# A change to a kernel

A Trainium2 kernel in raw Bass. Each change is traced through the code before it is run; then its result is given, and at the end why.

## The inputs

From the reference program:

~~~python
D_MODEL = 1024
BATCH = 1
SEQ = 512
DEPTH = 2
CHUNK = 64
Q_BLOCK = 128
N_MIXERS = 2
FOX_HEADS = 16
FOX_HEAD_DIM = D_MODEL // FOX_HEADS
HGRN_EXPAND = 128
HGRN_HEADS = D_MODEL // HGRN_EXPAND
HGRN_HEAD_DIM = HGRN_EXPAND
D_FF = -(-8 * D_MODEL // (3 * 256)) * 256
N_FOX = (DEPTH + 1) // 2
N_HGRN = DEPTH // 2
EPS = 1e-6
NORM_EPS = 1e-6
SB_HEADS = 8
SB_HEAD_DIM = 64
SB_WIDTH = SB_HEADS * SB_HEAD_DIM
POOL_WINDOWS = (2, 4, 8, 16)
POOL_GROUPS = len(POOL_WINDOWS)
POOL_WIDTH = D_MODEL - SB_WIDTH
POOL_GROUP_DIM = POOL_WIDTH // POOL_GROUPS
EVEN_IN_WIDTH = 3 * SB_WIDTH + POOL_WIDTH
EVEN_MIX_WIDTH = SB_WIDTH + POOL_WIDTH
GLA_HEADS = 4
GLA_KEY_WIDTH = D_MODEL // 2
GLA_VALUE_WIDTH = D_MODEL
GLA_KEY_DIM = GLA_KEY_WIDTH // GLA_HEADS
GLA_VALUE_DIM = GLA_VALUE_WIDTH // GLA_HEADS
GLA_GATE_RANK = 16
GLA_TAU = 16.0
ODD_IN_WIDTH = 2 * GLA_KEY_WIDTH + 2 * GLA_VALUE_WIDTH + GLA_GATE_RANK
FFN_HIDDEN = 2816
CONV_WIDTH = 3
N_EVEN = (DEPTH + 1) // 2
def setup_inputs(seed=0):
    out = dict(first_inputs(seed))
    for name, value in second_inputs(seed + 1).items():
        if name != "x":
            out[name + "_2"] = value
    return out
def setup_inputs(seed=0):
    import zlib
    import numpy as np
    out = dict(_drawn_inputs(seed))
    spreads = {}
    factors = {'hgrn_gnorm': 4.157,
     'mix_norm_even_2': 6.95,
     'sb_q_gain_2': 8.0,
     'sb_k_gain_2': 8.0,
     'mix_norm_odd_2': 5.328,
     'gla_b_a_2': 32.794,
     'gla_o_gain_2': 24.482,
     'ffn_norm_2': 5.411,
     'ffn_conv_b_2': 8.0}
    for name, (base, spread) in spreads.items():
        noise = np.random.default_rng([zlib.crc32(name.encode()), seed]).standard_normal(out[name].shape)
        drawn = base * np.exp(spread * noise) if base else spread * noise
        out[name] = __import__('jax').numpy.asarray(drawn.astype(out[name].dtype))
    for name, factor in factors.items():
        out[name] = (out[name] * factor).astype(out[name].dtype)
    return out
~~~

## The kernel

This version passes the check below. Parts that the changes do not touch are left out, as marked.

~~~python
from contextlib import ExitStack, contextmanager
import concourse.bass as bass
import numpy as np
from concourse import mybir
F32 = mybir.dt.float32
F32R = mybir.dt.float32r
U32 = mybir.dt.uint32
ACT = mybir.ActivationFunctionType
ALU = mybir.AluOpType
AX_X = mybir.AxisListType.X
P = 128
T = 512
TT = T // P
D = 1024
DT = D // P
FF = 2816
FT = FF // P
IN_UNIT = DT * P
# ... lines 19 to 21 left out
EPS = 1e-6
# ... lines 23 to 27 left out
SB_DIM = 64
# ... lines 29 to 53 left out
COL, _at = {}, 0
# ... lines 55 to 60 left out
    COL[_name] = _at
    _at += _n
N_COLS = _at
# ... lines 64 to 67 left out
PRE_SUM = [0, 2, 4, 6, 8, 9, 10, 11]
# ... lines 69 to 71 left out
def means_at(q):
    return q + 1 + min((q + 1) // 2, len(POST_SUM))
# ... lines 74 to 76 left out
MEAN_BANK = [3, 3, 3, 3, 7, 3, 7, 3]
VALUE_BANK = {0: (0, 4), 2: (0, 4), 4: (4,), 6: (4, 0)}
def build(nc, io, stop=8):
# ... lines 80 to 85 left out
    with ExitStack() as ctx:
        sems = {}
        SHARED = {
# ... lines 89 to 92 left out
            "gla_low": ("fx_logit", 1), "gla_gate_hi": ("fx_gate_hi", 1), "gla_gate": ("fx_gate", 2),
            "gla_min": ("fx_setup", 7), "gla_abs": ("fx_ls", 3),
        }
        def sem(name):
            name = SHARED.get(name, (name,))[0]
            if name not in sems:
                sems[name] = ctx.enter_context(nc.semaphore(name))
            return sems[name]
# ... lines 101 to 116 left out
        x_hi = fixed("x_hi", [P, DT, T], F32R)
        x_lo = fixed("x_lo", [P, DT, T], F32R)
# ... lines 119 to 123 left out
        cols = fixed("cols", [P, N_COLS])
        ident = fixed("ident", [P, P])
        ones = fixed("ones", [P, P])
        at_sq = place[0]
        sq = fixed("sq", [P, 2, T])
        sq_sum = fixed("sq_sum", [P, T])
        ln_ms = fixed("ln_ms", [P, T])
# ... lines 131 to 137 stand in the diff
        class Region:
            def __init__(self, tag):
                self.tag, self.at = tag, arena
            def take(self, name, shape, dt=F32, at=None):
                size = 4 * int(np.prod(shape[1:]))
                offset = self.at if at is None else at
                if at is None:
                    self.at += (size + 31) // 32 * 32
                    assert self.at <= arena_end, (self.tag, name, self.at - arena_end)
                t = nc.alloc_sbuf_tensor_at(f"{self.tag}_{name}", shape, dt, offset=offset)
                return t
        ps = [ctx.enter_context(nc.psum_tensor(f"bank{i}", [P, T], F32)) for i in range(8)]
# ... lines 150 to 163 left out
        def convert_act(act, slot, u, size):
            act.wait_ge(sem(f"raw_ready{slot % 2}"), 8 * (u - slot % 2) + 16)
            act.wait_ge(sem("unit_used"), u + 1)
            nc.scalar.activation(w_hi[:, slot, 0:size], raw[:, slot % 2, 0:size], ACT.Copy).then_inc(sem("hi_ready"), 1)
        def convert_dve(dve, slot, u, size):
            dve.wait_ge(sem("hi_ready"), u + 1)
            nc.vector.tensor_tensor(w_lo[:, slot, 0:size], raw[:, slot % 2, 0:size],
                                    w_hi[:, slot, 0:size].bitcast(F32), ALU.subtract).then_inc(sem("split_ready"), 1)
# ... lines 172 to 185 left out
        def mm3(out, w, x, first, last):
            nc.tensor.matmul(out, w[0], x[0], start=first, stop=False)
            nc.tensor.matmul(out, w[0], x[1], start=False, stop=False)
            return nc.tensor.matmul(out, w[1], x[0], start=False, stop=last)
        def pe_unit_k(slot, bank, ks):
            for k in ks:
                ins = mm3(ps[bank][:], [w[:, slot, k * P:(k + 1) * P] for w in (w_hi, w_lo)],
# ... lines 193 to 283 left out
        def pe_token_group(pe, s, name, b, bank, second):
            def product(k, tt, w_part, x_part, first, last, half=None):
                w = (w_hi, w_lo)[w_part][:, k // 2, 0:IN_UNIT].rearrange("p (n k x) -> p n k x", n=2, k=2)[:, :, k % 2, :]
                return nc.tensor.matmul(ps[bank + tt][:].rearrange("p (n x) -> p n x", n=2),
                                        (x_hi, x_lo)[x_part][:, k, tt * P:(tt + 1) * P], w, start=first, stop=last)
            pe_group(pe, s, u_of(name) + 4 * b, second, product, True)
        def pe_feature_group(pe, s, name, bank, second):
            def product(k, n, w_part, x_part, first, last, half=slice(0, T)):
                at = 256 * n + P * (k % 2)
                return nc.tensor.matmul(ps[bank + n][:, half], (w_hi, w_lo)[w_part][:, k // 2, at:at + P],
                                        (x_hi, x_lo)[x_part][:, k, half], start=first, stop=last)
# ... lines 295 to 299 left out
        def add_before(dve, s, i):
# ... lines 301 to 304 left out
                dve.wait_ge(sem("pre_added"), 7 * s + i - 1)
            so_far = sq[:, 0, :] if i == 1 else sq_sum[:]
            nc.vector.tensor_tensor(sq_sum[:], so_far, sq[:, i % 2, :], ALU.add).then_inc(sem("pre_added"), 1)
        def pe_means_before(pe, s):
            bank = MEAN_BANK[s]
            pe.wait_ge(sem("pre_added"), 7 * s + 7)
# ... lines 311 to 321 stand in the diff
            nc.scalar.activation(sq[:, i % 2, :], src, ACT.Square).then_inc(sem("post_square"), 1)
        def add_after(dve, s, i):
            if not 1 <= i <= DT - 2:
                return
            dve.wait_ge(sem("post_square"), DT * s + i + 1)
            if i >= 2:
                dve.wait_ge(sem("post_added"), 6 * s + i - 1)
            so_far = sq[:, 0, :] if i == 1 else sq_sum[:]
            nc.vector.tensor_tensor(sq_sum[:], so_far, sq[:, i % 2, :], ALU.add).then_inc(sem("post_added"), 1)
        POST_BANKS = ((1, 2), (7, 6)) * 2
        LAST_BANKS = ((3, 0), (2, 3)) * 2
        def pe_means_half(pe, s):
            pe.wait_ge(sem("post_added"), 6 * s + 6)
            pe.wait_ge(sem("y_ready"), DT * s + DT - 1)
            for bank, half in zip(POST_BANKS[s], HALVES):
                nc.tensor.matmul(ps[bank][:, half], ones[:], sq_sum[:, half], start=True, stop=False)
            pe.wait_ge(sem("post_half"), s + 1)
            nc.tensor.matmul(ps[POST_BANKS[s][0]][:, HALVES[0]], ones[:], sq[:, (DT - 1) % 2, HALVES[0]],
                             start=False, stop=True).then_inc(sem("ms_ready"), 1)
        def pe_means_after(pe, s):
            pe.wait_ge(sem("post_square"), DT * s + DT)
            nc.tensor.matmul(ps[POST_BANKS[s][1]][:, HALVES[1]], ones[:], sq[:, (DT - 1) % 2, HALVES[1]],
                             start=False, stop=True).then_inc(sem("ms_ready"), 1)
        def act_rstd(act, q, bank, cols_of=slice(0, T), before=0):
            count = means_at(q) - before
            act.wait_ge(sem("ms_ready"), count)
# ... lines 348 to 360 stand in the diff
        FIRST_COLS = 8 * DT
        def first_part(t, k):
            return t[:, 0, 0:IN_UNIT].rearrange("p (n k x) -> p n k x", n=2, k=2)[:, :, k, :]
        def first_hi(k):
            return nc.scalar.activation(first_part(w_hi, k), first_part(raw, k), ACT.Copy)
        def first_lo(k):
            return nc.vector.tensor_tensor(first_part(w_lo, k), first_part(raw, k), first_part(w_hi, k).bitcast(F32), ALU.subtract)
        def gained_half(s, i, half):
            g = PRE_GAIN[s] + i
            return nc.scalar.activation(x_hi[:, i, half], h[:, i, half], ACT.Copy, scale=cols[:, g:g + 1])
# ... lines 371 to 373 left out
        def low_half(i, s, half):
            g = PRE_GAIN[s] + i
            return nc.vector.scalar_tensor_tensor(x_lo[:, i, half], h[:, i, half], cols[:, g:g + 1],
                                                  x_hi[:, i, half].bitcast(F32), ALU.mult, ALU.subtract)
        def gained_lo(dve, s, i):
            g = PRE_GAIN[s] + i
            dve.wait_ge(sem("xt_hi"), DT * s + i + 1)
            nc.vector.scalar_tensor_tensor(x_lo[:, i, :], h[:, i, :], cols[:, g:g + 1], x_hi[:, i, :].bitcast(F32),
                                           ALU.mult, ALU.subtract).then_inc(sem("xt_ready"), 1)
        def act_enter(act, s, values=None, middle=None):
            unit = u_of(FIRST[s])
            conv = lambda e: convert_act(act, e % 4, unit + e, IN_UNIT)
# ... lines 386 to 421 left out
                for tt in (2, 3):
                    group_done(act, FIRST[s], 0, tt)
                    act_value(values(0, tt), ps[VALUE_BANK[s][0] + tt], None, "v_raw")
            conv(6)
            conv(7)
# ... lines 427 to 433 stand in the diff
            for tt in (2, 3):
                act.wait_ge(sem("v_raw"), s + tt - 1)
                out = values(0, tt)
                nc.scalar.activation(out, out, ACT.Copy, scale=rstd_col[:, tt:tt + 1]).then_inc(sem("tokens_out"), 1)
            if middle is not None:
                middle()
            for k in range(DT):
                act.wait_ge(sem("xn_ready"), DT * (s // 2) + k + 1)
                nc.scalar.activation(x_hi[:, k, :], xn[:, k, :], ACT.Copy).then_inc(sem("xhi_ready"), 1)
# ... lines 443 to 450 left out
        def act_value(out, bank, tt, done):
            src = bank[:].rearrange("p (a b) -> p a b", a=out.shape[1])
            if tt is None:
                nc.scalar.activation(out, src, ACT.Copy).then_inc(sem(done), 1)
            else:
                nc.scalar.activation(out, src, ACT.Copy, scale=rstd_col[:, tt:tt + 1]).then_inc(sem(done), 1)
        def dve_enter(dve, s, middle=None, second=None):
            unit = u_of(FIRST[s])
            split = lambda e: convert_dve(dve, e % 4, unit + e, IN_UNIT)
# ... lines 460 to 473 left out
            elif s <= 4:
# ... lines 475 to 477 left out
                def scaled(i, half=slice(0, T)):
                    nc.vector.tensor_tensor(y[:, i, half], y[:, i, half], rstd[:, half], ALU.mult).then_inc(sem("post_ready"), 1)
                def added(i, half=slice(0, T)):
                    return nc.vector.tensor_tensor(h[:, i, half], h[:, i, half], y[:, i, half], ALU.add)
                def low(n, i):
# ... lines 483 to 488 left out
                for n in (0, 1):
                    dve.wait_ge(sem("rstd_ready"), means_at(POST_SUM[r]) - 1 + n)
                    for i in range(HALF_TILES):
# ... lines 492 to 494 left out
                        if i:
                            low(n, i - 1)
                        elif n:
                            low(0, HALF_TILES - 1)
# ... lines 499 to 501 left out
                low(1, HALF_TILES - 1)
# ... lines 503 to 511 left out
                    add_before(dve, s, i)
            else:
                for e in range(3, 6):
                    split(e)
            split(6)
# ... lines 517 to 525 stand in the diff
                else:
                    dve.wait_ge(sem("x_used"), 4 * (s // 2) + k // 2 + 1)
                g = PRE_GAIN[s] + k
                nc.vector.scalar_tensor_tensor(xn[:, k, :], h[:, k, :], cols[:, g:g + 1], rstd[:], ALU.mult,
                                               ALU.mult).then_inc(sem("xn_ready"), 1)
            normal(0)
            for k in range(DT):
# ... lines 533 to 537 left out
                nc.vector.tensor_tensor(x_lo[:, k, :], xn[:, k, :], x_hi[:, k, :].bitcast(F32),
                                        ALU.subtract).then_inc(sem("x_ready"), 1)
# ... lines 540 to 548 left out
        def last_act(act, s, u):
# ... lines 550 to 553 left out
            def copied(n, done):
                nc.scalar.activation(y[:, i, HALVES[n]], ps[LAST_BANKS[s][n]][:, HALVES[n]], ACT.Copy,
                                     scale=cols[:, g:g + 1]).then_inc(sem(done), 1)
# ... lines 557 to 570 left out
        def tile_act(act, s, i, bank, u):
            if s < 4 and i == DT - 1:
                last_act(act, s, u)
            elif s < 4:
# ... lines 575 to 577 left out
                nc.scalar.activation(y[:, i, :], ps[bank][:], ACT.Copy, scale=cols[:, g:g + 1]).then_inc(sem("y_ready"), 1)
# ... lines 579 to 582 left out
        def tile_dve(dve, s, i, bank, u):
# ... lines 584 to 590 left out
            nc.vector.tensor_tensor(h[:, i, :], h[:, i, :], ps[bank][:], ALU.add).then_inc(sem("h_ready"), 1)
# ... lines 592 to 602 left out
        def pe_ffn(pe, s):
# ... lines 604 to 607 left out
            def up_body(j, u, last):
                for c in range(4):
# ... lines 610 to 613 left out
                    elif c == 3:
                        pe.wait_ge(sem("ln_ready"), means_at(PRE_SUM[s]))
# ... lines 616 to 691 left out
        def act_ffn(act, s):
            f = s // 2
            act_enter(act, s)
            def up_body(j, u, last):
                for p in range(2):
# ... lines 697 to 704 left out
                    else:
                        m = FT * (f - 2) + ft
                        cb = COL[f"conv{f - 2}"]
                        for half, buf in enumerate((silu[:, p, :], conv_g[:])):
# ... lines 709 to 711 left out
                            nc.scalar.activation(buf, ps[up_bank(j, 2 * p + half)][:], ACT.Identity,
                                                 bias=cols[:, bass.ds(cb + 6 * FT + idx, 1)],
                                                 scale=cols[:, bass.ds(cb + 4 * FT + idx, 1)]).then_inc(sem("tap_ready"), 1)
# ... lines 715 to 720 left out
                    nc.scalar.activation(a_hi[:, ft, :], gated[:, p, :], ACT.Copy).then_inc(sem("ahi_ready"), 1)
# ... lines 722 to 730 left out
        def dve_ffn(dve, s):
            f = s // 2
            dve_enter(dve, s)
            dve.wait_ge(sem("rstd_ready"), means_at(PRE_SUM[s]))
            def low_part(ft, p):
                dve.wait_ge(sem("ahi_ready"), FT * f + ft + 1)
                nc.vector.tensor_tensor(a_lo[:, ft, :], gated[:, p, :], a_hi[:, ft, :].bitcast(F32),
                                        ALU.subtract).then_inc(sem("a_ready"), 1)
            def up_body(j, u, last):
                for p in range(2):
# ... lines 741 to 743 left out
                    def scale(half):
# ... lines 745 to 749 left out
                        nc.vector.tensor_tensor(bank[:], bank[:], rstd[:], ALU.mult).then_inc(sem("scaled"), 1)
                    def taps(half, buf):
# ... lines 752 to 755 left out
                        nc.vector.scalar_tensor_tensor(buf[:, 1:T], bank[:, 0:T - 1],
                                                       cols[:, bass.ds(cb + 2 * FT + idx, 1)], buf[:, 1:T],
                                                       ALU.mult, ALU.add).then_inc(sem("tap1_ready"), 1)
                        dve.wait_ge(sem("tap1_ready"), 2 * m + half + 1)
                        nc.vector.scalar_tensor_tensor(buf[:, 2:T], bank[:, 0:T - 2],
                                                       cols[:, bass.ds(cb + idx, 1)], buf[:, 2:T],
                                                       ALU.mult, ALU.add).then_inc(sem("conv_ready"), 1)
# ... lines 763 to 845 left out
        def dve_ahead_only(dve, name, lo=0, hi=None):
# ... lines 847 to 920 left out
        def values_pe(v, pt, bank=7):
# ... lines 922 to 1004 left out
        def act_fox(act):
            def gate_split():
                act.wait_ge(sem("cols_loaded"), 32)
                act.wait_ge(sem("gate_loaded"), 16)
                nc.scalar.activation(sixteens(gate_hi), gate_eight(), ACT.Copy).then_inc(sem("fx_gate_hi"), 1)
# ... lines 1010 to 1013 left out
            nc.scalar.activation(g_abs[:], ps[3][:], ACT.Abs, bias=b).then_inc(sem("fx_ls"), 1)
            act.wait_ge(sem("fx_ls"), 1)
            nc.scalar.activation(g_exp[:], g_abs[:], ACT.Exp, scale=-1.0).then_inc(sem("fx_ls"), 1)
            act.wait_ge(sem("fx_ls"), 2)
            nc.scalar.activation(g_abs[:], g_exp[:], ACT.Ln, bias=1.0).then_inc(sem("fx_ls"), 1)
# ... lines 1019 to 1024 left out
            def query(m):
                used(act, u0 + 2 * m)
                nc.scalar.activation(q_hi[:], ps[0][:], ACT.Copy, scale=0.125).then_inc(sem("fx_qh"), 1)
            def key(m):
                used(act, u0 + 2 * m + 1)
                nc.scalar.activation(k_hi[:], ps[1][:], ACT.Copy).then_inc(sem("fx_kh"), 1)
# ... lines 1031 to 1035 left out
            def turned(m, hd):
                wait(act, "fx_turned", 2 * m + hd + 1)
                for bank, at, n, to in FOX_PT_PARTS[hd]:
                    nc.scalar.activation(fpt[hd][:, to:to + n], ps[bank][:, at:at + n], ACT.Copy).then_inc(sem("fx_pt"), 1)
            def output(m):
                wait(act, "fx_pv", m + 1)
                nc.scalar.activation(mix_hi[:, m, :], ps[7][:], ACT.Copy).then_inc(sem("fx_outh"), 1)
# ... lines 1043 to 1060 left out
        def dve_fox(dve):
# ... lines 1062 to 1068 left out
            def gate_split():
                dve.wait_ge(sem("cols_loaded"), 32)
                dve.wait_ge(sem("fx_gate_hi"), 1)
                nc.vector.tensor_tensor(sixteens(gate_lo), gate_eight(), sixteens(gate_hi).bitcast(F32),
                                        ALU.subtract).then_inc(sem("fx_gate"), 2)
# ... lines 1074 to 1083 left out
                nc.vector.tensor_reduce(c_sel[:], odd, AX_X, ALU.add).then_inc(sem("fx_zero"), 1)
# ... lines 1085 to 1137 left out
            def normalise(m, hd):
# ... lines 1139 to 1141 left out
                for qt in range(TT):
                    sl = cols_of(qt)
# ... lines 1144 to 1171 left out
        def pool_fox(pool):
            for a in range(0, P, 16):
                rows, of = slice(a, a + 16), slice(a // 32 * 32, a // 32 * 32 + 16)
                for to, at, n in ((0, COL["fox_b"], 1), (1, COL["onehot"], FOX_HEADS)):
                    pool.dma_start(c_cols[rows, to:to + n], io["cols"][of, at:at + n], allow_slow_non_contiguous=True).then_inc(sem("fx_rows"), 16)
# ... lines 1177 to 1242 left out
        def pe_hgrn(pe):
# ... lines 1244 to 1262 left out
            def near(m):
                wait(pe, "hg_pr", 6 * m + 6)
                wait(pe, "hg_acc", 4 * m)
                for tt in range(TT):
                    sl = slice(tt * P, (tt + 1) * P)
# ... lines 1268 to 1280 left out
            def output(b):
# ... lines 1282 to 1286 left out
                for tt in range(TT):
                    sl = slice(tt * P, (tt + 1) * P)
# ... lines 1289 to 1362 left out
        def act_hgrn(act):
# ... lines 1364 to 1374 left out
            for p in range(HEADS + 3):
                m, b, o = p - 1, p - 2, p - 3
                proj, lev, out, norm = p < HEADS, 0 <= m < HEADS, 0 <= b < HEADS, 0 <= o < HEADS
                def level(l):
# ... lines 1379 to 1381 left out
                    elif lev:
# ... lines 1383 to 1385 left out
                        for tt in range(TT):
                            mid = tt * P + 63
                            nc.scalar.activation(lv[0][:, tt * P:mid + 1], hb[:, tt * P:mid + 1], ACT.Exp,
                                                 bias=hb[:, mid:mid + 1], scale=-1.0)
                        wait(act, "hg_neg", m + 1)
                        for tt in range(TT):
                            sl = slice(tt * P + 64, (tt + 1) * P)
# ... lines 1393 to 1435 left out
                def decayed():
                    if lev:
                        wait(act, "hg_kdt", m)
                        for tt in range(TT):
                            sl = slice(tt * P, (tt + 1) * P)
# ... lines 1441 to 1500 left out
        def dve_hgrn(dve):
# ... lines 1502 to 1529 left out
            def take(head, l):
                sc = scs[head % 2][:]
                wait(dve, "hg_acc", 4 * head + l - 1)
                if l == 4:
                    nc.vector.copy_predicated(tiles(sc), lv_mask[:, 3:4, :].to_broadcast([P, TT, P]),
                                              tiles(ps[6][:])).then_inc(sem("hg_acc"), 1)
                    return
                bank = ps[2 + l // 2][:, 256 * (l % 2):256 * (l % 2) + 256]
                y_ = 64 >> l
                out = sc.rearrange("p (t g x y) -> p t g x y", t=TT, x=2, y=y_)[:, :, :, 1, :]
                mask = lv_mask[:, l - 1:l, :].rearrange("p o (g x y) -> p o g x y", x=2, y=y_)[:, :, :, 1, :]
                nc.vector.copy_predicated(out, mask.to_broadcast([P, TT, 64 // y_, y_]),
                                          bank.rearrange("p (t g y) -> p t g y", t=TT, y=y_)).then_inc(sem("hg_acc"), 1)
            for p in range(HEADS + 3):
# ... lines 1544 to 1584 left out
                def states():
                    if out:
# ... lines 1587 to 1590 left out
                        for c in (1, 2):
                            wait(dve, "hg_st", 3 * b + c)
                            nc.vector.scalar_tensor_tensor(st[:, c, :], st[:, c - 1, :], decs[b % 2][:, c:c + 1],
                                                           ps[5][:, c * P:(c + 1) * P], ALU.mult, ALU.add).then_inc(sem("hg_st"), 1)
                def normed():
                    if norm:
                        wait(dve, "hg_rstd", 2 * o + 2)
                        g = COL["hgrn_norm"]
                        nc.vector.scalar_tensor_tensor(ho, ps[7][:], cols[:, g:g + 1], hr, ALU.mult, ALU.mult).then_inc(sem("hg_on"), 1)
# ... lines 1600 to 1611 left out
                if proj:
# ... lines 1613 to 1638 left out
                    nc.vector.tensor_scalar(hk[p % 2][:], sg1, lbt[:, 8, p:p + 1], lbt[:, 7, p:p + 1],
                                            ALU.mult, ALU.add).then_inc(sem("hg_k"), 1)
# ... lines 1641 to 1643 left out
                    nc.vector.tensor_tensor_scan(hb[:], scan_mask[:], sg0, 0.0, ALU.mult, ALU.add).then_inc(sem("hg_b"), 1)
# ... lines 1645 to 1664 left out
        def pool_hgrn(pool):
            used(pool, u_of("hgrn_v") - 1)
            nc.gpsimd.dma_start(lv_mask[:], io["lv_mask"]).then_inc(sem("hg_consts"), 16)
            nc.gpsimd.dma_start(scan_mask[:], io["scan_mask"]).then_inc(sem("hg_consts"), 16)
            for m in range(HEADS):
                wait(pool, "hg_b", m + 1)
                for l in range(1, LEVELS):
# ... lines 1672 to 1675 left out
                    nc.gpsimd.tensor_tensor(d_[:, :, 0, :], middle, b_[:, :, 0, :], ALU.subtract).then_inc(sem("hg_d"), 1)
                wait(pool, "hg_lv", 5 * m)
                v = lambda t: t.rearrange("p (g x) -> p g x", x=8)
                nc.gpsimd.tensor_tensor(v(near_q[:]), v(hb[:]), v(hb[:])[:, :, 3:4].to_broadcast([P, T // 8, 8]),
                                        ALU.subtract).then_inc(sem("hg_d"), 1)
# ... lines 1681 to 1828 left out
        def act_sb(act):
# ... lines 1830 to 1832 left out
            def raw_out(n, unit, bank):
# ... lines 1834 to 1837 left out
                nc.scalar.activation(qk_of(n)[:], ps[bank][:], ACT.Copy).then_inc(sem("sb_raw"), 1)
            def norm_ln(n):
                wait(act, "sb_ms", n + 1)
                nc.scalar.activation(factors[n], ps[NORM_BANK[n]][:], ACT.Ln, bias=SB_DIM * EPS if n % 2 == 0 else EPS,
                                     scale=1.0 if n % 2 == 0 else 1.0 / SB_DIM).then_inc(sem("sb_ln"), 1)
            def norm_exp(n):
                wait(act, "sb_ln", n + 1)
                nc.scalar.activation(factors[n], factors[n], ACT.Exp, scale=-0.5).then_inc(sem("sb_rstd"), 1)
            def pool_input(g, unit, bank):
                used(act, unit)
                nc.scalar.activation(px[:, g, :], ps[bank][:], ACT.Copy).then_inc(sem("sb_px"), 1)
# ... lines 1849 to 1857 left out
            def turned(m, hd):
                wait(act, "sb_turned", 2 * m + hd + 1)
                for bank, at, n, to in PT_PARTS[hd]:
                    nc.scalar.activation(s_fail[hd][:, to:to + n], ps[bank][:, at:at + n], ACT.Copy).then_inc(sem("sb_pt"), 1)
            def output(m):
                wait(act, "sb_pv", m + 1)
                nc.scalar.activation(mix_hi[:, m, :], ps[SB_VALUES[m]][:], ACT.Copy).then_inc(sem("sb_outh"), 1)
            def pool_scaled(n):
# ... lines 1866 to 1869 left out
                nc.scalar.activation(B[2], ps[1][:], ACT.Copy, scale=cols[:, c:c + 1]).then_inc(sem("sb_pscaled"), 1)
                wait(act, "sb_pscaled", n + 1)
                nc.scalar.activation(mix_hi[:, 4 + g, :], B[2], ACT.Copy).then_inc(sem("sb_phi"), 1)
# ... lines 1873 to 1942 left out
        def dve_sb(dve):
# ... lines 1944 to 1955 left out
            def pool_window(n):
# ... lines 1957 to 1964 left out
                for r in range(g + 1):
# ... lines 1966 to 1968 left out
                    nc.vector.tensor_tensor(dst[:, sh:T], src[:, sh:T], src[:, 0:T - sh], ALU.add).then_inc(sem("sb_window"), 1)
# ... lines 1970 to 1975 left out
                nc.vector.tensor_tensor(px[:, g, 0:16], dst[:, 0:16], px[:, g, 0:16], ALU.subtract).then_inc(sem("sb_pooled"), 1)
            def pool_low(n):
                g = POOL_ORDER[n]
                wait(dve, "sb_phi", n + 1)
                nc.vector.tensor_tensor(mix_lo[:, 4 + g, :], B[2], mix_hi[:, 4 + g, :].bitcast(F32),
                                        ALU.subtract).then_inc(sem("sb_pool_out"), 1)
# ... lines 1982 to 1988 left out
            def remaining(m, heads=(0, 1)):
                for g, (hd, tiles, _) in enumerate(SB_GROUPS):
# ... lines 1991 to 1994 left out
                    for qt in tiles:
                        n = P * (qt + 1)
                        rev = s_fail[hd][:, cols_of(qt)][:, ::-1]
                        nc.vector.tensor_tensor_scan(rev, rev, s_zero[:, 0:n], 1.0, ALU.mult, ALU.add).then_inc(sem("sb_cum"), 1)
# ... lines 1999 to 2005 left out
            def output(m):
                wait(dve, "sb_outh", m + 1)
                nc.vector.tensor_tensor(mix_lo[:, m, :], ps[SB_VALUES[m]][:], mix_hi[:, m, :].bitcast(F32),
                                        ALU.subtract).then_inc(sem("sb_out"), 1)
            for n in range(4):
                group_done(dve, "sb_qk", 0, n)
                nc.vector.tensor_tensor(qk_of(n)[:], ps[n][:], rstd[:], ALU.mult).then_inc(sem("sb_scaled"), 1)
# ... lines 2013 to 2044 left out
        def pool_sb(pool):
            used(pool, u_of("sb_v") - 1)
            for part, (to, of) in enumerate(((ROWS, ROWS), (ROWS, ROWS[::-1]))):
                for i, name in enumerate(("ident", "negmask_strict")):
                    if part:
                        for a, b in zip(to, of):
                            nc.gpsimd.dma_start(s_mask_raw[a, 2 + i, :], io[name][b, :]).then_inc(sem("sb_consts"), 16)
                    else:
                        nc.gpsimd.dma_start(s_mask_raw[:, i, :], io[name]).then_inc(sem("sb_consts"), 16)
            for dst, name in ((s_block, "block_ones"), (p_inv, "pool_inv"), (pool_w, "pool_w")):
                nc.gpsimd.dma_start(dst[:], io[name]).then_inc(sem("sb_consts"), 16)
# ... lines 2056 to 2066 left out
        gst = ga.take("st", [P, NCH, 2 * P])
        ga.at = at_st + 24 * 1024
        gdec = ga.take("dec", [P, NCH])
        g_ssq = ga.take("ssq", [P, TT])
        g_rs = ga.take("rs", [P, TT])
        g_tokens = (2, 7)
# ... lines 2073 to 2084 stand in the diff
            wait(pe, "gla_gate", 1)
# ... lines 2086 to 2099 stand in the diff
            pe.wait_ge(sem("gates_out"), 14)
            wait(pe, "gla_min", 4)
            u0 = u_of("gla_qk")
            def out_ready(e, k):
                wait(e, "gla_out", k + 1)
            def part(c, ks):
# ... lines 2106 to 2127 left out
            def turn_back(o):
                wait(pe, "gla_scaled", TT * o + TT)
                for vt in range(2):
                    for t in range(TT):
                        ins = nc.tensor.transpose(ps[g_tokens[vt]][:, t * P:(t + 1) * P], g_on[:, t, vt * P:(vt + 1) * P], ident[:])
# ... lines 2133 to 2164 left out
            part(0, [4, 5])
            turn_back(3)
            part(1, [4, 5])
            part(2, [4, 5])
            part(3, [0, 1, 2, 3, 4, 5])
            pe_out(pe, 6, "gla_out", out_ready, GLA_OUT)
# ... lines 2171 to 2177 stand in the diff
            def decays():
                for i in range(4):
                    wait(act, "gla_logit", 4)
                    c = COL["gla_b"] + i
                    nc.scalar.activation(g_ls[:, i, :], ps[4 + i][:], ACT.Abs, bias=cols[:, c:c + 1]).then_inc(sem("gla_abs"), 1)
                wait(act, "gla_abs", 4)
                nc.scalar.activation(g_ls[:], g_ls[:], ACT.Exp, scale=-1.0).then_inc(sem("gla_exp"), 1)
                wait(act, "gla_exp", 1)
                nc.scalar.activation(g_ls[:], g_ls[:], ACT.Ln, bias=1.0).then_inc(sem("gla_ln"), 1)
            act_gates(act, "gla_r", ggate, decays)
            u0, u_out = u_of("gla_qk"), u_of("gla_out")
            for p in range(GLA_HEADS + 2):
                m, o = p - 1, p - 2
                proj, mix, norm = p < GLA_HEADS, 0 <= m < GLA_HEADS, 0 <= o < GLA_HEADS
                if mix:
                    wait(act, "gla_kdt", m + 1)
                    wait(act, "gla_ds", 8 * m)
                    nc.scalar.activation(gkd[:], ps[6][:].rearrange("p (t c) -> p t c", t=TT), ACT.Copy).then_inc(sem("gla_kdh"), 1)
# ... lines 2196 to 2199 left out
                if norm:
                    for vt in range(2):
                        wait(act, "gla_on", 2 * o + vt + 1)
                        nc.scalar.activation(mix_hi[:, 2 * o + vt, :], B[2 + vt], ACT.Copy).then_inc(sem("gla_outh"), 1)
                if mix and not proj:
                    ahead(convert_act, act, "gla_out", 1, u_out + 1, False)
                if proj:
                    used(act, u0 + 2 * p)
                    wait(act, "gla_o", 8 * (p - 1))
                    nc.scalar.activation(gqs[p % 2][:], ps[0][:], ACT.Copy, scale=float(P) ** -0.5).then_inc(sem("gla_q"), 1)
                    ahead(convert_act, act, "gla_qk", 2 * (p % 2) + 1, u0 + 2 * p + 1, p >= GLA_HEADS - 2)
                    wait(act, "gla_diff", p + 1)
                    nc.scalar.activation(B[0], B[1], ACT.Exp, scale=1.0 / GLA_TAU).then_inc(sem("gla_decay"), 1)
                    wait(act, "gla_st", 8 * p)
                    nc.scalar.activation(gdec[:], gcum[:, p, :].rearrange("p (g x) -> p g x", x=CHUNK)[:, :, CHUNK - 1],
                                         ACT.Exp, scale=1.0 / GLA_TAU).then_inc(sem("gla_dec"), 1)
                if mix:
# ... lines 2217 to 2222 left out
                    nc.scalar.activation(g_rs[:], g_ssq[:], ACT.Ln, bias=EPS, scale=1.0 / 256).then_inc(sem("gla_rstd"), 1)
                    wait(act, "gla_rstd", 2 * m + 1)
                    nc.scalar.activation(g_rs[:], g_rs[:], ACT.Exp, scale=-0.5).then_inc(sem("gla_rstd"), 1)
                    wait(act, "gla_rstd", 2 * m + 2)
                    for t in range(TT):
                        nc.scalar.activation(g_on[:, t, :], ps[g_tokens[t // 2]][:, (t % 2) * 256:(t % 2 + 1) * 256], ACT.Copy,
                                             scale=g_rs[:, t:t + 1]).then_inc(sem("gla_scaled"), 1)
            act_out(act, 6, "gla_out", GLA_OUT)
# ... lines 2231 to 2237 stand in the diff
                wait(dve, "gla_abs", i + 1)
                c = COL["gla_b"] + i
                nc.vector.tensor_scalar(gcum[:, i, :], ps[4 + i][:], cols[:, c:c + 1], 0.0, ALU.add, ALU.min).then_inc(sem("gla_min"), 1)
            dve_ahead_only(dve, "gla_r", 1, 2)
            wait(dve, "gla_min", 4)
            wait(dve, "gla_ln", 1)
            for i in range(4):
                nc.vector.tensor_tensor(g_ls[:, i, :], gcum[:, i, :], g_ls[:, i, :], ALU.subtract).then_inc(sem("gla_la"), 1)
            dve_ahead_only(dve, "gla_r", 2, 3)
            for i in range(4):
                wait(dve, "gla_la", i + 1)
                nc.vector.tensor_tensor_scan(gcum[:, i, :], g_scan[:], g_ls[:, i, :], 0.0, ALU.mult, ALU.add).then_inc(sem("gla_cum"), 1)
# ... lines 2250 to 2254 left out
            for p in range(GLA_HEADS + 2):
# ... lines 2256 to 2261 left out
                def normed():
                    for vt in range(2):
                        wait(dve, "gla_back", 2 * o + vt + 1)
                        wait(dve, "gla_out", 2 * (o - 1) + vt + 1)
                        g = COL["gla_norm"] + vt
                        nc.vector.scalar_tensor_tensor(B[2 + vt], ps[g_tokens[vt]][:], cols[:, g:g + 1], ggate[:, 2 * o + vt, :],
# ... lines 2268 to 2270 left out
                if mix:
                    wait(dve, "gla_dec", m + 1)
                    for c in range(NCH):
# ... lines 2274 to 2279 left out
                        else:
                            wait(dve, "gla_st", 8 * m + c)
                            nc.vector.scalar_tensor_tensor(gst[:, c, :], gst[:, c - 1, :], gdec[:, c:c + 1], ds_, ALU.mult,
                                                           ALU.add).then_inc(sem("gla_st"), 1)
                if norm and proj:
                    normed()
                if proj:
# ... lines 2287 to 2289 left out
                    nc.vector.tensor_tensor(v(B[1]), cum[:, :, CHUNK - 1:CHUNK].to_broadcast([P, NCH, CHUNK]), cum,
                                            ALU.subtract).then_inc(sem("gla_diff"), 1)
                if norm:
                    for vt in range(2):
                        wait(dve, "gla_outh", 2 * o + vt + 1)
                        nc.vector.tensor_tensor(mix_lo[:, 2 * o + vt, :], B[2 + vt], mix_hi[:, 2 * o + vt, :].bitcast(F32),
                                                ALU.subtract).then_inc(sem("gla_out"), 1)
# ... lines 2297 to 2302 left out
                    nc.vector.tensor_tensor(B[1], ps[1][:], B[0], ALU.mult).then_inc(sem("gla_kd"), 1)
            dve_out(dve, 6, "gla_out", GLA_OUT)
        def pool_gla(pool):
            used(pool, u_of("gla_v") - 1)
            nc.gpsimd.dma_start(g_scan[:], io["scan_mask"]).then_inc(sem("gla_consts"), 16)
            gate_columns = io["gla_gate"].rearrange("p (k c) -> p k c", k=DT)[:, :, 0:32]
# ... lines 2309 to 2315 stand in the diff
        block = ctx.enter_context(nc.Block())
        TOKEN_PHASES = ("fox_v", "hgrn_v", "sb_v", "gla_v")
        def token_unit(sp, src, b, c, slot):
            at = (c % 2) * 512
            w = src[4 * b + c // 2:4 * b + 4:2, :, at:at + 512].rearrange("n p x -> p n x")
            return sp.dma_start(raw[:, slot, 0:IN_UNIT].rearrange("p (n x) -> p n x", n=2), w)
# ... lines 2322 to 2324 left out
        def feature_unit(sp, src, c, slot):
            w = src[0:4, :, 256 * c:256 * (c + 1)].rearrange("n p x -> p n x")
            return sp.dma_start(raw[:, slot, 0:IN_UNIT].rearrange("p (n x) -> p n x", n=4), w)
        @block.sync
        def _(sp):
            def fetch(name, i):
# ... lines 2331 to 2334 left out
                src = io["w_" + name] if name != "sb_mix" else io[MIXED[i][0]][MIXED[i][1]]
# ... lines 2336 to 2344 left out
            def tile(i):
                sp.dma_start(h[:, i, :], io["x"][i]).then_inc(sem(f"h_loaded{i}"), 16)
            first = io["w_fox_v"][0:4:2, :, 0:512].rearrange("n p x -> p n x")
            for k, done in enumerate(("first_raw", "raw_ready0")):
                at = slice(256 * k, 256 * k + 256)
                if k:
                    sp.wait_ge(sem("first_raw"), 16)
                sp.dma_start(raw[:, 0, 0:IN_UNIT].rearrange("p (n x) -> p n x", n=2)[:, :, at],
                             first[:, :, at]).then_inc(sem(done), 16)
                if k == 0:
                    sp.dma_start(cols[:, 0:FIRST_COLS], io["cols"][:, 0:FIRST_COLS]).then_inc(sem("cols_loaded"), 16)
# ... lines 2356 to 2366 left out
            sp.dma_start(cols[:, FIRST_COLS:N_COLS], io["cols"][:, FIRST_COLS:]).then_inc(sem("cols_loaded"), 16)
            for dst, name in ((ones[:], "ones"), (ident[:], "ident"), (f_mask[:], "negmask")):
                sp.dma_start(dst, io[name]).then_inc(sem("consts_loaded"), 16)
            sp.dma_start(gate_raw[:], io["fox_gate"]).then_inc(sem("gate_loaded"), 16)
            for name in order:
# ... lines 2372 to 2379 left out
                def loaded(j):
                    for slot in range(2):
                        i = 2 * j + slot
                        sp.wait_ge(sem("split_ready"), ph.first + i - 1)
                        sp.dma_start(raw[:, slot, 0:ph.size], io["w_" + name][i]).then_inc(sem(f"raw_ready{slot}"), 16)
                repeat(sp, plain // 2, ph.count // 2, loaded)
            for i in range(DT):
                sp.wait_ge(sem("h_ready"), 8 * (stop - 1) + i + 1)
                sp.dma_start(io["out"][i], h[:, i, :]).then_inc(sem("out_stored"), 16)
# ... lines 2389 to 2495 left out
def program(nc, arrays, stop=8):
    io = {n: nc.dram_tensor(f"in_{n}", a.shape, mybir.dt.from_np(a.dtype), kind="ExternalInput").ap()
          for n, a in arrays.items()}
    io["out"] = nc.dram_tensor("out_h", (DT, P, T), F32, kind="ExternalOutput").ap()
# ... lines 2500 to 2508 left out
~~~

## The check

Each version is built for the chip and then run in the instruction-level simulator with its race detector on. The run must end, and the outputs must be finite and agree with the reference within bounds. A version can fail by a data race, a semaphore race, a deadlock, NaN or inf, wrong values, a read of memory that it has not written, or a refusal by the build. The simulator fills memory that was never written with NaN and refuses most reads of bytes that still belong to an earlier tile. The race detector takes semaphore waits and drains, with what follows from them, as order. Queue order serves between TensorE's matmuls and transposes, except in the row-tile case below; on another engine it does not order a compute instruction's write after an earlier compute instruction's read, whatever the distance. It also counts as data races, when nothing orders them, two engines on one PSUM bank and 32-partition quadrant, reads included; two matmuls from different row tiles of one tiling mode into one bank and quadrant; and two Pool instructions in which different Q7 cores both read or both write the same 16 partitions, the cores being counted from each operand's start partition. A wait on an engine's compute instruction covers its earlier compute instructions. Most reads of SBUF or PSUM bytes last written under another tensor's name are refused, padding included.

## Change 1, to the kernel above

~~~diff
--- before.py
+++ after.py
@@ -131,7 +131,6 @@
         rstd = fixed("rstd", [P, T])
         gated = fixed("gated", [P, 2, T], at=at_sq)
         silu = fixed("silu", [P, 2, T], at=at_sq + 8 * T)
-        ln_col = cols[:, COL["ln_col"]:COL["ln_col"] + TT]
         rstd_col = cols[:, COL["rstd_col"]:COL["rstd_col"] + TT]
         arena = (place[0] + LINE - 1) // LINE * LINE
         arena_end = nc.sbuf_usable_end
@@ -311,11 +310,6 @@
             if s % 2 == 0:
                 pe.wait_ge(sem("v_raw"), s + 2)
             nc.tensor.matmul(ps[bank][:], ones[:], sq_sum[:], start=True, stop=True).then_inc(sem("ms_ready"), 1)
-            if s % 2 == 0:
-                for tt in range(TT):
-                    ins = nc.tensor.matmul(ps[bank - 1][:, tt:tt + 1], sq_sum[:, tt * P:(tt + 1) * P], ones[:, 0:1],
-                                           start=True, stop=True)
-                ins.then_inc(sem("col_ms"), 1)
         def square_after(act, s, i, src):
             if i >= 2:
                 act.wait_ge(sem("post_added"), 6 * s + max(1, i - 2))
@@ -348,13 +342,11 @@
             nc.scalar.activation(ln_ms[:, cols_of], ps[bank][:, cols_of], ACT.Ln, bias=EPS, scale=1.0 / D).then_inc(sem("ln_ready"), 1)
             act.wait_ge(sem("ln_ready"), count)
             nc.scalar.activation(rstd[:, cols_of], ln_ms[:, cols_of], ACT.Exp, scale=-0.5).then_inc(sem("rstd_ready"), 1)
-        def act_rstd_columns(act, s):
-            n = s // 2 + 1
-            act.wait_ge(sem("col_ms"), n)
-            nc.scalar.activation(ln_col, ps[MEAN_BANK[s] - 1][:, 0:TT], ACT.Ln, bias=EPS, scale=1.0 / D).then_inc(sem("col_ln"), 1)
-            act.wait_ge(sem("col_ln"), n)
-            nc.scalar.activation(rstd_col, ln_col, ACT.Exp, scale=-0.5).then_inc(sem("col_rstd"), 1)
-            act.wait_ge(sem("col_rstd"), n)
+        def dve_rstd_columns(s):
+            for tt in range(TT):
+                sl = slice(tt * P, (tt + 1) * P)
+                nc.vector.tensor_tensor_reduce(ln_ms[:, sl], rstd[:, sl], ident[:], 1.0, 0.0, ALU.mult, ALU.add,
+                                               rstd_col[:, tt:tt + 1]).then_inc(sem("col_rstd"), 1)
         def gained_hi(act, s, i):
             g = PRE_GAIN[s] + i
             nc.scalar.activation(x_hi[:, i, :], h[:, i, :], ACT.Copy, scale=cols[:, g:g + 1]).then_inc(sem("xt_hi"), 1)
@@ -427,7 +419,7 @@
             act_rstd(act, PRE_SUM[s], MEAN_BANK[s])
             if s % 2:
                 return
-            act_rstd_columns(act, s)
+            act.wait_ge(sem("col_rstd"), TT * (s // 2 + 1))
             for tt in (0, 1):
                 group_done(act, FIRST[s], 0, tt)
                 act_value(values(0, tt), ps[VALUE_BANK[s][0] + tt], tt, "tokens_out")
@@ -517,9 +509,10 @@
             split(7)
             if s % 2:
                 return
+            dve.wait_ge(sem("rstd_ready"), means_at(PRE_SUM[s]))
+            dve_rstd_columns(s)
             if middle is not None:
                 middle()
-            dve.wait_ge(sem("rstd_ready"), means_at(PRE_SUM[s]))
             def normal(k):
                 if k % 2:
                     used(dve, unit + 4 + k // 2)
@@ -2073,12 +2066,13 @@
         G = Region("gla_setup"); G.at = at_st
         g_raw = G.take("raw", [P, IN_UNIT])
         g_hi = G.take("hi", [P, IN_UNIT], F32R)
-        g_lo = G.take("lo", [P, IN_UNIT], F32R)
         a_low = G.take("a_low", [P, T])
         w_a2 = G.take("w_a2", [P, T])
         g_scan = G.take("scan_mask", [P, T])
         assert G.at <= at_st + 24 * 1024
-        GLA_CONSTS = 16 * 9
+        GLA_CONSTS = 16 * 13
+        def gate_pairs(t):
+            return t[:].rearrange("p (g o c) -> p g o c", o=2, c=16)
         def pe_gla(pe):
             pe_token_group(pe, 6, "gla_v", 0, 4, False)
             pe_token_group(pe, 6, "gla_v", 1, 0, True)
@@ -2086,14 +2080,14 @@
             pe.wait_ge(sem("tokens_out"), 24)
             for k in range(DT):
                 pe.wait_ge(sem("x_ready"), DT * 3 + k + 1)
-                ins = mm3(ps[7][:], [x[:, k * P:(k + 1) * P] for x in (g_hi, g_lo)], [x_hi[:, k, :], x_lo[:, k, :]],
-                          k == 0, k == DT - 1)
+                nc.tensor.matmul(ps[7][:], g_hi[:, k * P:(k + 1) * P], x_hi[:, k, :], start=k == 0, stop=False)
+                ins = nc.tensor.matmul(ps[7][:], g_hi[:, k * P:(k + 1) * P], x_lo[:, k, :], start=False, stop=k == DT - 1)
             ins.then_inc(sem("gla_low"), 1)
             pe.wait_ge(sem("tokens_out"), 28)
             def logits():
                 wait(pe, "gla_alow", 1)
                 for i in range(4):
-                    rows = slice(32 * i, 32 * i + 16)
+                    rows = slice(32 * i, 32 * i + 32)
                     nc.tensor.matmul(ps[4 + i][:], w_a2[rows, i * P:(i + 1) * P], a_low[rows, :], start=True,
                                      stop=True).then_inc(sem("gla_logit"), 1)
             pe_gates(pe, 6, "gla_r", 8, logits)
@@ -2171,7 +2165,8 @@
         def act_gla(act):
             def gate_split():
                 wait(act, "gla_consts", GLA_CONSTS)
-                nc.scalar.activation(g_hi[:], g_raw[:], ACT.Copy).then_inc(sem("gla_gate_hi"), 1)
+                nc.scalar.activation(gate_pairs(g_hi), gate_pairs(g_raw)[:, :, 0:1, :].to_broadcast([P, IN_UNIT // 32, 2, 16]),
+                                     ACT.Copy).then_inc(sem("gla_gate_hi"), 1)
             act_enter(act, 6, lambda b, tt: gv[:, 2 * b:2 * b + 2, tt, :], gate_split)
             wait(act, "gla_low", 1)
             nc.scalar.activation(a_low[:], ps[7][:], ACT.Copy).then_inc(sem("gla_alow"), 1)
@@ -2231,7 +2226,8 @@
         def dve_gla(dve):
             def gate_split():
                 wait(dve, "gla_gate_hi", 1)
-                nc.vector.tensor_tensor(g_lo[:], g_raw[:], g_hi[:].bitcast(F32), ALU.subtract).then_inc(sem("gla_gate"), 1)
+                low = gate_pairs(g_hi)[:, :, 1, :]
+                nc.vector.tensor_tensor(low, gate_pairs(g_raw)[:, :, 0, :], low.bitcast(F32), ALU.subtract).then_inc(sem("gla_gate"), 1)
             dve_enter(dve, 6, gate_split)
             dve_ahead_only(dve, "gla_r", 0, 1)
             for i in range(4):
@@ -2309,7 +2305,8 @@
             for i in range(4):
                 nc.gpsimd.dma_start(g_raw[:].rearrange("p (k c) -> p k c", k=DT)[:, :, 32 * i:32 * i + 32],
                                     gate_columns).then_inc(sem("gla_consts"), 16)
-                nc.gpsimd.dma_start(w_a2[32 * i:32 * i + 16, :], io["w_a2"]).then_inc(sem("gla_consts"), 16)
+                for a in (32 * i, 32 * i + 16):
+                    nc.gpsimd.dma_start(w_a2[a:a + 16, :], io["w_a2"]).then_inc(sem("gla_consts"), 16)
         CONST_DMAS = 16 * 3
         SUB = {0: (pe_fox, act_fox, dve_fox, pool_fox), 2: (pe_hgrn, act_hgrn, dve_hgrn, pool_hgrn),
                4: (pe_sb, act_sb, dve_sb, pool_sb), 6: (pe_gla, act_gla, dve_gla, pool_gla)}
~~~

### Trace

**Step 1, the hunks in order.**
- Setup: the alias `ln_col` goes, and `rstd_col` stays.
- `pe_means_before`: four one-column matmuls into bank `MEAN_BANK[s] - 1` and the `col_ms` increment go.
- `act_rstd_columns` (ACT) becomes `dve_rstd_columns` (DVE). It has four `tensor_tensor_reduce` over `rstd` and `ident`, with scratch in `ln_ms`, results in `rstd_col`, and `col_rstd` +1 each.
- `act_enter`: ACT now waits `col_rstd >= TT * (s // 2 + 1)`.
- `dve_enter`: the `rstd_ready` wait moves ahead of `middle()`, and the reduction follows it.
- GLA setup: `g_lo` goes, later tensors move down 4 KiB, `GLA_CONSTS` becomes 16 * 13, and `gate_pairs` is new.
- `pe_gla`: two matmuls per k replace three, and `rows` grows from 16 to 32.
- ACT and DVE `gate_split`: high parts go in both halves of each 32 columns of `g_hi`, then the second half becomes the low part.
- Pool: eight `w_a2` DMAs instead of four.

**Step 2, the values in `rstd_col`.** The `ones` matmul puts the same column sums on every partition, so `rstd[p, t]` does not depend on p. For tt = 0 the product of `rstd[:, 0:128]` and `ident` leaves `rstd[p, p]` and 127 zeros, and the sum is the factor of token p. For tt = 3 it is `rstd[p, 384 + p]`. This is what the column matmuls gave, [P, 1] per tt. With finite `rstd`, multiplying by 0 or 1 and adding zeros loses nothing.

**Step 3, the operands of the reduce.** Both inputs are fp32 in SBUF from partition 0, the output is [128, 128] fp32, and the accumulator is [128, 1]. The engine takes two tensor streams, and both start in the same quadrant, so the hang rule the Trainium skill gives for two Vector instructions with no wait between them has no trigger. The positional order (scale, scalar, op0, op1, accumulator) cannot be checked from printed lines; the values 1.0, 0.0, mult, add fit such an operation.

**Step 4, is `ln_ms` raced?** ACT's Exp reads `ln_ms` and increments `rstd_ready`. DVE runs `dve.wait_ge(sem("rstd_ready"), means_at(PRE_SUM[s]))` before its first write there, so that read is finished. ACT's next write comes after its wait on `col_rstd`. The four increments give 4, 8, 12 and 16 for s = 0, 2, 4, 6, and the waits ask for 4, 8, 12 and 16. All four reductions are therefore finished before ACT moves on.

**Step 5, is `rstd_col` raced?** At s = 2 DVE overwrites columns that ACT read as `scale` during s = 0. Those reads precede the Exp whose increment DVE awaits, and a wait on an engine's compute instruction covers its earlier compute instructions. The new reads in `act_value` follow the `col_rstd` wait.
The other writer of these columns of the `cols` tensor is the load of `cols[:, FIRST_COLS:N_COLS]`. The position of `rstd_col` is left out. In the old code, no foreign wait stood between the Exp and the ACT write of `ln_col` except `col_ms`, and PE took no wait between `ms_ready` and `col_ms`. Whatever ordered the load before the old ACT writes therefore already precedes the Exp, and DVE inherits it through `rstd_ready`.

**Step 6, is `ident` loaded when DVE reads it at s = 0?** The DVE hunk has no `consts_loaded` wait. `ones`, `ident` and `f_mask` share that semaphore for 48 in all. PE's matmul on `ones` needs a wait, and only the full count identifies the `ones` load, since increments from three DMAs mix. That PE wait is left out, but `CONST_DMAS = 16 * 3` is its natural count. The order then runs PE, `ms_ready`, ACT, `rstd_ready`, DVE.

**Step 7, can ACT and DVE block one another?** ACT's order is `conv(6)`, `conv(7)`, `act_rstd`, the `col_rstd` wait, token outputs, `middle()`. DVE's is `split(6)`, `split(7)`, `rstd_ready`, reductions, `middle()`. The splits need only `hi_ready` from converts ahead of ACT's wait. `act_rstd` needs `ms_ready`, which rests on `pre_added` (DVE, earlier) and `v_raw` at s + 2 (ACT, before `conv(6)`).
Does the earlier `rstd_ready` wait starve anything? At s = 0 and s = 6 DVE's `middle()` waits for a gate increment made in ACT's `middle()`, itself after `act_rstd`, so the old order already depended on that Exp. No cycle forms.

**Step 8, what went with the removed matmuls.** The `col_ms` wait ordered ACT behind PE's column products on `MEAN_BANK[s] - 1`. Those products and their ACT reader disappear together, so that bank has fewer accesses. Later ACT reads of value banks keep `group_done(act, FIRST[s], 0, tt)`. `sq_sum` loses a late reader. The removed `col_ln` wait guarded only `ln_col`.

**Step 9, the gate split.** `g_raw` is [128, 1024] and `gate_pairs` makes [128, 32, 2, 16]. For g = 0 columns 0:16 hold the weights, and ACT broadcasts them over o = 0 and 1, writing all 1024 columns of `g_hi` rounded. DVE waits `gla_gate_hi`, then puts raw minus high into columns 16:32. `low` is read and written at identical addresses elementwise in one instruction. The last group, g = 31, covers columns 992:1024. The broadcast shape [P, 32, 2, 16] matches the output. PE's `wait(pe, "gla_gate", 1)` covers DVE's write and, through it, ACT's. The single DVE increment is unchanged, so the shared base count holds.

**Step 10, the products.** For each k, 128 columns of `g_hi` give 128 rows of bank 7: rows 32i to 32i + 15 hold high times x, and the next 16 hold low times x. The start flag is at k = 0 on the first matmul, and stop is on the k = 7 second one. The logits then contract 32 rows against two copies of `w_a2`, giving (high + low) times x times `w_a2`. This contains the old three products plus low times `x_lo`. Row tiles at 0, 32, 64 and 96 write banks 4, 5, 6 and 7 separately, so the row-tile conflict on one bank does not arise. Bank 7 for i = 3 is written after `gla_alow`, which follows ACT's read.

**Step 11, constants and counts.** DMAs: one scan mask, four gate copies, eight `w_a2` pieces, so 13. The wait is 16 * 13 = 208. The pieces start at partitions 0, 16, ..., 112 and fill all 128 rows, so the formerly unwritten rows that `rows` now reads have data. PE reaches them through ACT's `gla_consts` wait and the gate chain.

**Step 12, the moved tensors.** Offsets from `at_st`: raw 0, hi 4096, `a_low` 8192, `w_a2` 10240, `g_scan` 12288, end 14336, against 24576. `gst` takes 8 * 256 * 4 = 8192 bytes, covering only raw and hi, so `g_scan` is not struck. All three moved tensors are written under their own names before being read. Pool still takes its `used` wait before writing; earlier tenants at 10 to 14 KiB are left out.

**Step 13, forecast.** No printed line leads to a fault. The riskiest new access is DVE's write of `ln_ms` and `rstd_col`; it is closed by the `rstd_ready` wait ahead and the `col_rstd` wait behind. What remains is the reduce's unseen signature and the unseen `consts_loaded` wait. A pass is expected.

Verdict before the run: it passes the check (chance of passing: 82 in 100).

### Result

The version passed the check. It also gave the right result on a Trainium2 chip.

## Why change 1 passed

A near version deadlocked:

~~~text
DeadlockException: Deadlock detected!
simulate(): machine quiescent with 5 timeline(s) still parked — deadlock:
  Core 0: DVE waits for ACT, ACT waits for DVE.
  The program has branches, so an instruction said to be still to come may never run.
  Core 0: DVE is stuck at I-13389 (EventSemaphore, just before kernel.py:1065): fx_gate_hi (Sem202) is 0 and must be >= 1. ACT I-10196 (Activation, kernel.py:1002) would add 1, but comes 6 instructions after I-10186, where ACT is stuck; 1 more instruction would add to it.
[cut]
~~~

From that version to this one:

~~~diff
--- before.py
+++ after.py
@@ -510,8 +510,8 @@
             if s % 2:
                 return
+            dve.wait_ge(sem("rstd_ready"), means_at(PRE_SUM[s]))
+            dve_rstd_columns(s)
             if middle is not None:
                 middle()
-            dve.wait_ge(sem("rstd_ready"), means_at(PRE_SUM[s]))
-            dve_rstd_columns(s)
             def normal(k):
                 if k % 2:
~~~

The easiest break was the order inside `dve_enter`. ACT runs `act.wait_ge(sem("col_rstd"), TT * (s // 2 + 1))` before its token outputs and before its own `middle()`, and only `dve_rstd_columns` increments `col_rstd`. DVE's `middle()` is `gate_split`, which for s = 0 waits `dve.wait_ge(sem("fx_gate_hi"), 1)`, and that increment comes from ACT's `middle()`. This version does the `rstd_ready` wait and the four reductions first, so `col_rstd` reaches 4, ACT passes, its gate part runs, and DVE's `middle()` is then served. `rstd_ready` comes from ACT's `act_rstd`, ahead of the `col_rstd` wait, so no cycle remains.

The near version put `middle()` before the reductions. DVE then stopped on `fx_gate_hi`, 0 against 1, while the adding ACT instruction lay 6 instructions behind the point where ACT was stuck. That point's semaphore is cut from the message; it is likely the `col_rstd` wait, which waits on reductions DVE had not reached.

The rule comes from the code and the message: each engine takes its own instructions in order, so two waits that each precede the other's increment never end. The near version on a chip: not run.

The trace in hindsight. The forecast was right. Step 7 decided it: it listed ACT's order with the `col_rstd` wait before `middle()` and DVE's with the reductions before `middle()`, and found no cycle. It weighed the early `rstd_ready` wait but did not say that the order of reductions and `middle()` was itself what prevented a cycle; step 13 ranked `ln_ms` and `rstd_col` riskiest instead. Recounted: `col_rstd` 4, 8, 12, 16; 13 DMAs, 208; offsets end at 14336 of 24576. Step 3's signature, step 5's load order, step 6's `consts_loaded` wait and step 12's earlier tenants rested on left-out lines. The passing run settles these for the checker, and the correct chip result shows the operand form of step 3 works there.

To carry over. When a result moves to another engine and a consumer waits for it, check that the producer makes it before any wait whose increment the consumer issues only after that new wait, callbacks such as `middle()` included.
